# A change to a kernel

A Trainium2 kernel in raw Bass. Each change is traced through the code before it is run; then its result is given, and at the end why.

## The inputs

From the reference program:

~~~python
D_MODEL = 1024
BATCH = 1
SEQ = 256
DEPTH = 2
HEAD_DIM = 64
HEADS_PER_GROUP = 8
DILATION_GROUPS = ((128, 1), (512, 4), (2048, 16))
N_GROUPS = len(DILATION_GROUPS)
ATTN_WIDTH = N_GROUPS * HEADS_PER_GROUP * HEAD_DIM
ATTN_OUT_WIDTH = HEADS_PER_GROUP * HEAD_DIM
CONV_CH = D_MODEL
CONV_WIDTH = 31
D_FF = ((8 * D_MODEL // 3 + 255) // 256) * 256
IN_WIDTH = 3 * ATTN_WIDTH + 2 * CONV_CH + 2 * D_MODEL
ROPE_THETA = 10000.0
Q_BLOCK = 128
EPS = 1e-6
NEG = -1e30
RNN_WIDTH = 1024
RNN_BLOCKS = 16
RNN_CONV = 4
LRU_C = 8.0
NSA_HEADS = 16
NSA_KV_HEADS = 4
GQA_REP = NSA_HEADS // NSA_KV_HEADS
CMP_BLOCK = 32
CMP_STRIDE = 16
CMP_HIDDEN = 128
SLC_BLOCK = 64
SLC_TOPK = 4
WINDOW = 256
Q_CHUNK = 64
FORCE_BONUS = 1.0e4
ROPE_THETA_2 = 500000.0
ROPE_DIM = HEAD_DIM // 4
SC_WIDTH = D_MODEL
SC_CONV = 3
D_FF_2 = 2816
FFN_CONV = 3
NEG_2 = -1e30
AB_SPLITS = (RNN_WIDTH, RNN_WIDTH, NSA_HEADS * HEAD_DIM) + (NSA_KV_HEADS * HEAD_DIM,) * 6 + (3 * NSA_HEADS,)
def setup_inputs(seed=0):
    out = dict(first_inputs(seed))
    for name, value in second_inputs(seed + 1).items():
        if name != "x":
            out[name + "_2"] = value
    return out
def setup_inputs(seed=0):
    import zlib
    import numpy as np
    out = dict(_drawn_inputs(seed))
    spreads = {}
    factors = {'ffn1_norm': 2.679,
     'mix_norm': 3.199,
     'q_norm': 8.0,
     'k_norm': 8.0,
     'conv_ln_g': 2.694,
     'ffn2_norm': 3.201,
     'norm_ffn_post_2': 3.105,
     'lru_b_r_2': 8.0,
     'lru_b_i_2': 8.0,
     'cmp_pe_k_2': 45.493,
     'cmp_pe_v_2': 8.0,
     'sc_conv_b_2': 6.031,
     'ffn_conv_b_2': 3.492}
    for name, (base, spread) in spreads.items():
        noise = np.random.default_rng([zlib.crc32(name.encode()), seed]).standard_normal(out[name].shape)
        drawn = base * np.exp(spread * noise) if base else spread * noise
        out[name] = __import__('jax').numpy.asarray(drawn.astype(out[name].dtype))
    for name, factor in factors.items():
        out[name] = (out[name] * factor).astype(out[name].dtype)
    return out
~~~

## The kernel

This version passes the check below. Parts that the changes do not touch are left out, as marked.

~~~python
import math
from contextlib import ExitStack
import numpy as np
import concourse.bass as bass
from concourse import mybir
ALU = mybir.AluOpType
ACT = mybir.ActivationFunctionType
F32 = mybir.dt.float32
F32R = mybir.dt.float32r
X_AXIS = mybir.AxisListType.X
P = 128
D_MODEL = 1024
SEQ = 256
DEPTH = 2
KT = D_MODEL // P
TT = SEQ // P
D_FF = 2816
FT = D_FF // P
HD = 64
GROUPS = 3
GH = 8
GT = GH * HD // P
QT = GROUPS * GT
# ... lines 24 to 27 left out
NSA_HEADS = 16
NSA_KV = 4
# ... lines 30 to 39 left out
MOD_PARTS = 6
RAW = 6
MOD_BUF = 2
# ... lines 43 to 48 left out
class Count:
    def __init__(self):
        self.count, self.now, self.per, self.before = {}, None, {}, {}
    def next(self, sem, k=1):
        self.count[sem.name] = n = self.count.get(sem.name, 0) + k
        return n if self.now is None else self.now * self.per[sem.name] + n
    def last(self, sem):
        return self.count[sem.name]
    def skip(self, sem, k):
        self.count[sem.name] = self.count.get(sem.name, 0) + k
    def turn(self, i, per):
        self.now, self.per = i, {sem.name: k for sem, k in per}
        self.before = {name: self.count.get(name, 0) for name in self.per}
# ... lines 62 to 67 left out
def vector_columns():
    at, n = {}, 0
    for l in range(DEPTH):
        for name, width in (("ffn1_norm", KT), ("mix_norm", KT), ("ffn2_norm", KT), ("final_norm", KT),
                            ("b_in", 2 * QT + 4 * KT), ("q_gain", GROUPS), ("q_gain_swapped", GROUPS),
                            ("k_gain", GROUPS), ("k_gain_swapped", GROUPS), ("conv_w", KT * CONV_TAPS),
                            ("conv_b", KT), ("conv_ln_g", KT), ("conv_ln_b", KT), ("b_conv_proj", KT),
                            ("mod_b", MOD_PARTS * KT), ("mix_pre", KT), ("mix_post", KT), ("ffn_pre", KT),
# ... lines 76 to 79 left out
                        ("lam", KT), ("sc_conv_w", KT * SHORT_TAPS), ("sc_conv_b", KT), ("pe_k", CMP_BLOCK // 2),
                        ("pe_v", CMP_BLOCK // 2), ("wk2", P), ("wv2", HD)):
        at[name, 0] = n
        n += width
    return at, n
# ... lines 85 to 91 stand in the diff
                      ("cmp0", N_CMP), ("cmp1", N_CMP), ("seen0", 1), ("seen1", 1),
                      ("own_rep", NSA_REP)):
    TABLES[_name] = (N_TAB, _width)
    N_TAB += _width
NORM_TAB = P + 2
def residue_order():
    return np.arange(SEQ).reshape(SEQ // 4, 2, 2).transpose(1, 0, 2).reshape(-1)
def shape_tables():
    t = {}
    eye = np.eye(P, dtype=np.float64)
    t["identity"] = eye
    t["mean_all"] = np.full((P, P), 1.0 / D_MODEL)
    head = np.kron(np.eye(P // HD), np.ones((HD, HD)))
    t["mean_head"] = head / HD
    def rotation(half):
        r = np.zeros((HD, HD))
        for d in range(half):
            r[d + half, d] = -1.0
# ... lines 110 to 116 stand in the diff
        pick[par] = 1.0
        t[f"dup{par}"] = np.kron(pick, np.concatenate([np.eye(HD)] * 2, 1))
        t[f"rotdup{par}"] = np.kron(pick, np.concatenate([rot16] * 2, 1))
    pos = np.arange(SEQ, dtype=np.float32)
    inv = np.float32(10000.0) ** (-np.arange(0, HD, 2, dtype=np.float32) / np.float32(HD))
# ... lines 122 to 128 stand in the diff
    c, s = np.ones((HD, SEQ)), np.zeros((HD, SEQ))
    c[:2 * half] = np.tile(np.cos(ang).T, (2, 1))
    s[:2 * half] = np.tile(np.sin(ang).T, (2, 1))
    t["cos16"], t["sin16"] = np.tile(c, (2, 1)), np.tile(s, (2, 1))
    for q in range(TT):
        i = order[q * P:(q + 1) * P][:, None]
        own = order[q * P:(q + 1) * P][None, :]
        blocks = []
        for (window, dil), keys in zip(((128, 1), (512, 4), (2048, 16)), (order[None, :], own, own)):
            ok = ((i - keys) % dil == 0) & (np.abs(i - keys) // dil <= window // (2 * dil))
            blocks.append(np.where(ok, 0.0, NEG))
        t[f"mask{q}"] = np.concatenate(blocks, 1)
# ... lines 141 to 145 left out
    t["own_rep"] = np.kron(np.eye(NSA_REP), np.ones((CMP_ROOM, 1)))
    t["one"] = np.ones((P, 1))
    t["eps"] = np.full((P, 1), EPS)
    return np.concatenate([t[n] for n in TABLES], 1).astype(np.float32)
def build(nc, x_in, weights, vecs_in, tables_in, bv_in, mod_in, out):
    with ExitStack() as ctx:
        def sb(name, *shape, dt=F32):
            return ctx.enter_context(nc.sbuf_tensor(name, [P, *shape], dt))
        def sem(name):
            return ctx.enter_context(nc.semaphore(name))
# ... lines 156 to 174 left out
        mod_room = sb("mod_w_buf", MOD_BUF + 2, TILE)
        mod_w, mod_sum = mod_room[:, 0:MOD_BUF], mod_room[:, MOD_BUF:]
        modv = sb("modv", DEPTH, MOD_PARTS, KT)
# ... lines 178 to 198 left out
        qf = take(QT, SEQ)
        kf = take(QT, SEQ)
        vt = take(TT, QT * P)
        gates = take(2 * KT, SEQ)
        z_buf = take(2, 2 * SEQ)
# ... lines 204 to 209 stand in the diff
        head_roots = nmax[:, TT * GH:TT * GH + 8 * TT].rearrange("p (b k) -> p b k", b=2)
        used[0] = 0
        zk = take(2, 2 * SEQ)
        kcs = take(2, NSA_KV, SEQ)
        xpad = take(KT, RNN_TAPS - 1 + SEQ)
# ... lines 215 to 221 left out
        it = take(KT, SEQ)
# ... lines 223 to 246 left out
        bank = [ctx.enter_context(nc.psum_tensor(f"bank{i}", [P, 512], F32)) for i in range(8)]
        UP = 4
        def half(b, k):
            return bank[b][:, k * SEQ:(k + 1) * SEQ]
        def two(ap):
            return ap.rearrange("p (a b) -> p a b", a=2)
        def tab(name):
            at, width = TABLES[name]
            return tabs[:, at:at + width]
        def vec(name, l, k=0, width=1):
            at = VEC[name, l] + k
            return vecs[:, at:at + width]
# ... lines 259 to 262 left out
        def compression_operand(kind):
            name = ("pe_k", "pe_v")[kind]
            for t in range(2):
                at = t * (HALF_BLOCK + P)
                pe = vec(name, 0, t * HALF_BLOCK, HALF_BLOCK)
# ... lines 268 to 292 left out
        hid_ready = sem("hidden_tile_ready")
        down_full = sem("down_bank_full")
        v_bias_full = sem("v_bias_loaded")
        high_ready = sem("high_part_ready")
        h_high = sem("normed_tile_high_part_ready")
        hm_full = sem("head_mean_in_psum")
# ... lines 299 to 306 stand in the diff
        cmean_full = sem("conv_mean_in_psum")
        centred = sem("conv_centred")
        csq_ready = sem("conv_squares_ready")
        cvar_full = sem("conv_variance_in_psum")
        croot = sem("conv_root_ready")
        cnorm = sem("conv_normed")
# ... lines 313 to 341 left out
        mod_w_full = [sem(f"mod_weight_full{i}") for i in range(MOD_BUF)]
        mod_w_used = sem("mod_weight_used")
# ... lines 344 to 378 left out
        def _(sp):
# ... lines 380 to 393 left out
            for n in range(whole * RAW, N_TILES):
                sp.wait_ge(lo_ready[n % SPLIT], (n - RAW) // SPLIT + 1)
                sp.dma_start(w_raw[:, n % RAW, :], weights[n]).then_inc(w_full[n % RAW], 16)
            sp.wait_ge(out_ready, w.next(out_ready))
            sp.dma_start(out, x[:, :, :]).then_inc(out_done, 16)
# ... lines 399 to 408 stand in the diff
            state = {"tile": 0, "pair": 0, "mod": 0, "release": False}
            owed = [None, None]
            pe.wait_ge(x_loaded, w.next(x_loaded, 32))
            def mm(o, lhs, rhs, start=True, stop=True, sig=None, share=False):
                ins = pe.matmul(o, lhs, rhs, start=start, stop=stop, skip_group_check=share)
                if sig is not None:
                    ins.then_inc(sig, 1)
                elif state["release"]:
                    ins.then_inc(w_used, 1)
                    state["release"] = False
                return ins
# ... lines 420 to 427 left out
            def product(o, n, k, hi, lo, first, last, sig=None, share=False):
                at = slice(k * P, k * P + P)
                mm(o, w_hi[:, n, at], hi, first, False, share=share)
                mm(o, w_hi[:, n, at], lo, False, False, share=share)
                mm(o, w_lo[:, n, at], hi, False, last, sig, share)
# ... lines 433 to 439 left out
            def column(o, each=None, sig=None, order=range(KT), hi=h_hi, lo=h_lo):
                n = slot()
                for k, kt in enumerate(order):
                    if each is not None:
                        pe.wait_ge(each, w.next(each))
                    product(o, n, kt, hi[:, kt, :], lo[:, kt, :], k == 0, k == KT - 1,
                            sig if k == KT - 1 else None)
                slot_done()
            def normed_pair(b):
                tiles = [slot(), slot()]
                for c, n in enumerate(tiles):
                    for kt in range(KT):
# ... lines 452 to 454 left out
                        mm(half(b, c), w_hi[:, n, at], h_hi[:, kt, :], (c, kt) == (0, 0), False, share=True)
                        mm(half(b, c), w_lo[:, n, at], h_hi[:, kt, :], False, False, share=True)
                for c, n in enumerate(tiles):
                    for kt in range(KT):
                        if c == 0:
                            pe.wait_ge(h_ready, w.next(h_ready))
                        mm(half(b, c), w_hi[:, n, kt * P:kt * P + P], h_lo[:, kt, :], False, kt == KT - 1,
                           pair_full if c and kt == KT - 1 else None, share=True)
                    slot_done()
            def column_pair(each=None, frees="pair", order=range(KT), between=None):
# ... lines 465 to 468 left out
                column(half(b, 0), each, order=order)
                if between is not None:
                    between()
                column(half(b, 1), sig=pair_full, order=order)
            def mean_squares():
                for kt in range(KT):
                    pe.wait_ge(sq_ready, w.next(sq_ready))
                    mm(half(6, 0), tab("mean_all"), work[:, kt, :], kt == 0, kt == KT - 1,
# ... lines 477 to 501 left out
            def token_product(o, tok, kt, n, at, first, last, sig=None):
                mm(o, h_hi[:, kt, tok], w_hi[:, n, at], first, False, share=True)
                mm(o, h_lo[:, kt, tok], w_hi[:, n, at], False, False, share=True)
                mm(o, h_hi[:, kt, tok], w_lo[:, n, at], False, last, sig, share=True)
# ... lines 506 to 525 left out
            def turn(o, src, sig=None):
                ins = pe.transpose(o, src, tab("identity"))
                if sig is not None:
                    ins.then_inc(sig, 1)
            def first_mixer(l):
                if l == 0:
                    pe.wait_ge(tabs_loaded, w.next(tabs_loaded, 16))
                for m in range(KT):
                    column_pair(h_ready if m == 0 else None)
                def qk_stats(i):
# ... lines 536 to 549 stand in the diff
                        pe.wait_ge(qk_ready, w.next(qk_ready))
                    for c in range(2):
                        for qt in range(TT):
                            for par in range(2):
                                at = (c * TT + qt) * 2 + par
                                mm(bank[6][par * HD:(par + 1) * HD, (c * TT + qt) * P:(c * TT + qt + 1) * P],
                                   head_roots[:, i % 2, at:at + 1].broadcast_to([P, HD]), tab("identity"),
                                   sig=spread_full if (c, qt, par) == (1, TT - 1, 1) else None)
                for i in range(QT):
# ... lines 559 to 561 left out
                for i in range(QT // 2):
                    token_pair()
                    if i == 0:
                        spread_roots(QT - 2)
                        qk_stats(QT - 1)
# ... lines 567 to 573 stand in the diff
                    if u >= 2:
                        pe.wait_ge(smax, w.next(smax))
                    for g in range(GROUPS):
                        k0, k1 = (0, SEQ) if g == 0 else (qt * P, (qt + 1) * P)
                        at = 0 if g == 0 else SEQ + (g - 1) * P
                        mm(bank[u % 2][:, at:at + k1 - k0],
                           qf[p0:p0 + HD, g * GT + hd // 2, qt * P:(qt + 1) * P],
                           kf[p0:p0 + HD, g * GT + hd // 2, k0:k1], sig=sc_full if g == GROUPS - 1 else None)
# ... lines 582 to 586 left out
                def values(u):
                    hd, qt = u // TT, u % TT
                    pe.wait_ge(pt_ready, w.next(pt_ready))
                    for b, (tt, g) in enumerate(((0, 0), (1, 0), (qt, 1), (qt, 2))):
                        mm(bank[6 + qt][:, hd * HD:(hd + 1) * HD], probs_t[:, u % 2, b * P:(b + 1) * P],
# ... lines 592 to 594 left out
                for u in range(units + 2):
                    if u < units:
                        scores(u)
                    if u < UNIT_GATES:
                        if u % 2 == 0:
                            gate_bank = pair_bank()
                        column(half(gate_bank, u % 2), sig=pair_full if u % 2 else None)
# ... lines 602 to 614 left out
                for kt in range(KT):
                    mm(half(6, 0), tab("mean_all"), conv[:, kt, :], kt == 0, kt == KT - 1,
                       cmean_full if kt == KT - 1 else None)
                pe.wait_ge(ya_ready, w.next(ya_ready))
                for i in range(KT // 2):
# ... lines 620 to 626 left out
                    if i == 1:
                        pe.wait_ge(csq_ready, w.next(csq_ready))
                        for kt in range(KT):
                            mm(half(6, 1), tab("mean_all"), work[:, kt, :], kt == 0, kt == KT - 1,
                               cvar_full if kt == KT - 1 else None)
                column_pair(csplit, order=list(range(GT, KT)) + list(range(GT)))
                for i in range(1, KT // 2):
                    column_pair(order=list(range(GT, KT)) + list(range(GT)))
                for i in range(KT // 2):
                    column_pair(gmix_ready if i == 0 else None, res_pair)
            def mod_cols():
                part = state["mod"]
                state["mod"] += 1
                pe.wait_ge(mod_w_used, KT * (part + 1))
                release, state["release"] = state["release"], False
                for m in range(KT):
                    mm(bank[7][:, m:m + 1], mod_sum[:, part % 2, m * P:(m + 1) * P], tab("one"),
                       sig=mod_col_full if m == KT - 1 else None)
                state["release"] = release
            def recurrent_nsa_mixer():
# ... lines 647 to 650 left out
                for kind in range(2):
                    for g in range(NSA_KV):
                        mm(half(2 * kind + g // 2, g % 2), tab(f"dup{g % 2}"),
                           zk[:, kind, (g // 2) * SEQ:(g // 2 + 1) * SEQ],
                           sig=kdup_full if g == NSA_KV - 1 else None)
                column_pair()
                column_pair()
                def q_rotated(i):
                    if i >= 2:
                        pe.wait_ge(qrot_free, w.next(qrot_free))
                    mm(bank[6 + i % 2][:, :], tab("rot16"), qn[:, 2 * i:2 * i + 2, :].rearrange("p a b -> p (a b)"),
                       sig=qrot_full)
                def k_rotated(kind):
                    for g in range(NSA_KV):
                        src = zk[:, kind, (g // 2) * SEQ:(g // 2 + 1) * SEQ]
                        mm(half(g // 2, g % 2), tab(f"dup{g % 2}"), src)
                        mm(half(2 + g // 2, g % 2), tab(f"rotdup{g % 2}"), src,
                           sig=kr_full if g == NSA_KV - 1 else None)
# ... lines 669 to 711 left out
                mm(bank[6][:, 0:NSA_KV * N_CMP], vec("wk2", 0, 0, P), hk)
                pe.wait_ge(hrep_ready, w.next(hrep_ready))
                for g in range(NSA_KV):
                    mm(bank[6][:, HD + g * HD:HD + (g + 1) * HD], hrep[:, g].rearrange("p a b -> p (a b)"),
                       vec("wv2", 0, 0, HD), sig=cmp_full if g == NSA_KV - 1 else None)
# ... lines 717 to 720 left out
                for qt in range(TT):
                    for par in range(2):
                        for k in range(NSA_HEADS // 2):
                            hd = 2 * k + par
                            g, p0 = hd // NSA_REP, HD * par
                            mm(bank[par][:, k * CMP_ROOM:k * CMP_ROOM + N_CMP], q_half(qn, hd, qt),
                               kcmp[p0:p0 + HD, g * N_CMP:(g + 1) * N_CMP],
                               sig=cs_full if (par, k) == (1, NSA_HEADS // 2 - 1) else None)
# ... lines 729 to 737 left out
                    for g in range(NSA_KV):
                        mm(half(6 + g // 2, g % 2), pct[:, g * P:(g + 1) * P],
                           v4[:, g].rearrange("p a b -> p (a b)"), sig=co_full if g == NSA_KV - 1 else None)
                pe.wait_ge(co_free, w.next(co_free))
                def scores(u):
# ... lines 743 to 746 left out
                    for br in range(2):
                        mm(bank[u % 2][:, br * length:(br + 1) * length], q_half(qr, hd, qt),
                           kr[p0:p0 + HD, br, hd // NSA_REP, 0:length], sig=sc_full if br else None)
# ... lines 750 to 755 left out
                def values(u):
# ... lines 757 to 762 left out
                    for br in range(2):
                        for kt in range(qt + 1):
                            at = (r * 2 + br) * HD
                            mm(bank[6 + lot % 2][:, at:at + HD],
# ... lines 767 to 800 left out
            for l in range(DEPTH):
# ... lines 802 to 810 left out
            for l in range(DEPTH):
# ... lines 812 to 817 left out
            assert state["mod"] == DEPTH * MOD_PARTS
            assert state["tile"] == N_TILES, (state["tile"], N_TILES)
        @block.scalar
        def _(act):
# ... lines 822 to 824 left out
            def first_vectors():
                act_f(c_act[:, :], vec("c", 0, 0, KT), ACT.Silu).then_inc(c_ready, 1)
# ... lines 827 to 836 left out
            def next_pair(tiles=2, wait=True):
# ... lines 838 to 841 left out
                else:
                    w.skip(pair_full, 1)
# ... lines 844 to 846 left out
            def squares(src, ready):
# ... lines 848 to 852 left out
                act_f(rinv[:, :], half(6, 0), ACT.Sqrt, bias=tab("eps")).then_inc(root_ready, 1)
            def norm(ready, shift):
                squares(x, ready)
                for kt in range(KT):
                    act.wait_ge(scaled, w.next(scaled))
                    act_f(h_hi[:, kt, :], work[:, kt, :], ACT.Identity,
                          bias=shift[:, kt:kt + 1] if shift is not None else 0.0).then_inc(h_high, 1)
                w.skip(h_ready, KT)
# ... lines 861 to 898 left out
            def first_mixer(l):
# ... lines 900 to 902 left out
                for m in range(KT):
                    b, _ = next_pair()
                    act_f(gate_a[:, m % 2, :], half(b, 1), ACT.Sigmoid,
                          bias=vec("b_in", l, KT + m)).then_inc(gate_ready, 1)
                    high_parts(state["tile"] + 2)
                def head_root(i):
                    act.wait_ge(hm_full, w.next(hm_full))
                    act_f(head_roots[:, i % 2, :], bank[2][:, 4 * TT * (i % 2):4 * TT * (i % 2 + 1)], ACT.Sqrt,
                          bias=tab("eps")).then_inc(hm_root, 1)
                for i in range(QT):
                    b, free = next_pair()
                    if i >= 1:
                        head_root(i - 1)
                    high_parts(state["tile"] + 2)
                    if i >= 2:
# ... lines 918 to 924 stand in the diff
                for i in range(QT // 2):
                    next_pair(wait=False)
                    if i == 0:
                        head_root(QT - 1)
                high_parts(state["tile"] + 2)
                def exponential(u):
                    act_f(probs[:, u % 2, :], scores_s[:, u % 2, :], ACT.Exp, bias=nmax[:, u:u + 1], scale=-1.0,
                          accum_out=rsum[:, u:u + 1]).then_inc(p_ready, 1)
                def gate_columns(u):
# ... lines 934 to 937 left out
                    if u % 2:
                        b, free = next_pair(0)
                        for c in range(2):
                            ins = act_f(gates[:, u - 1 + c, :], half(b, c), ACT.Identity,
                                        bias=vec("b_in", l, 2 * KT + 2 * QT + u - 1 + c))
                        ins.then_inc(free, 1)
                def gate_pair(i):
                    b, free = next_pair()
                    for c in range(2):
                        ins = act_f(gates[:, 2 * i + c, :], half(b, c), ACT.Sigmoid,
                                    bias=vec("b_in", l, 2 * KT + 2 * QT + 2 * i + c))
                    ins.then_inc(free, 1)
                def conv_silu(kt):
                    act.wait_ge(cnorm, w.next(cnorm))
                    act_f(work[:, kt, :].rearrange("p (h a l) -> p h a l", h=2, l=2),
                          conv[:, kt, :].rearrange("p (a h l) -> p h a l", h=2, l=2), ACT.Silu,
                          scale=vec("conv_ln_g", l, kt), bias=vec("conv_ln_b", l, kt)).then_inc(csilu, 1)
# ... lines 955 to 964 left out
                for i in range(KT // 2):
# ... lines 966 to 969 left out
                    if i == 1:
                        act.wait_ge(cvar_full, w.next(cvar_full))
                        act_f(rinv[:, :], half(6, 1), ACT.Sqrt, bias=tab("eps")).then_inc(croot, 1)
# ... lines 973 to 989 left out
            def recurrent_nsa_mixer():
# ... lines 991 to 995 left out
                for i in range(4):
                    b, free = next_pair()
                    act_f(qn[:, 2 * i:2 * i + 2, :], two(bank[b][:, :]), ACT.Copy).then_inc(free, 1)
# ... lines 999 to 1007 left out
                for m in range(KT):
# ... lines 1009 to 1011 left out
                    act_f(th[:, m, :], half(b, 0), ACT.Sigmoid, bias=vec("b_r", 0, m)).then_inc(act_link, 1)
                    act_f(it[:, m, :], half(b, 1), ACT.Sigmoid, bias=vec("b_i", 0, m)).then_inc(free, 1)
# ... lines 1014 to 1021 left out
                act_f(glog, two(bank[b][:, :])[:, :, 0:3 * NSA_HEADS], ACT.Sigmoid).then_inc(free, 1)
# ... lines 1023 to 1029 left out
                act_f(vsw[:, 0, :, :], two(bank[b][:, :]), ACT.Copy).then_inc(free, 1)
# ... lines 1031 to 1036 left out
                act_f(vsw[:, 1, :, :], two(bank[b][:, :]), ACT.Copy).then_inc(free, 1)
# ... lines 1038 to 1044 left out
                def gelu_input(i, func=ACT.Copy):
                    b, free = next_pair()
                    act_f(gg[:, 2 * i:2 * i + 2, :], two(bank[b][:, :]), func).then_inc(free, 1)
# ... lines 1048 to 1057 left out
                for kind in range(2):
                    at = kind * SEQ + (N_CMP + 1) * NSA_KV
                    ins = act_f(hb[:, kind:kind + 1], bank[3][:, at:at + 1], ACT.Identity,
                                bias=tiny[:, 6, kind:kind + 1])
                ins.then_inc(act_link, 1)
                act.wait_ge(act_link, w.next(act_link))
                for kind, o, ready in ((0, hk, hk_ready), (1, hv, hv_ready)):
                    at = kind * SEQ + NSA_KV
                    src = bank[3][:, at:at + NSA_KV * N_CMP].rearrange("p (n g) -> p g n", g=NSA_KV)
                    act_f(o.rearrange("p (g n) -> p g n", g=NSA_KV), src, ACT.Gelu_apprx_tanh,
                          bias=hb[:, kind:kind + 1]).then_inc(ready, 1)
# ... lines 1069 to 1077 left out
                def exponentials(u):
                    length = (u // NSA_HEADS + 1) * P
                    for br in range(2):
                        k = 2 * u + br
                        ins = act_f(p2[:, u % 2, br * length:(br + 1) * length],
                                    s2[:, u % 2, br * length:(br + 1) * length], ACT.Exp, bias=nmax[:, k:k + 1],
                                    scale=-1.0, accum_out=rsum[:, k:k + 1])
                    ins.then_inc(p_ready, 1)
                def rnn_columns(u):
# ... lines 1087 to 1090 left out
                    if u in RNN_UNITS:
# ... lines 1092 to 1094 left out
                        if k % 2:
                            b, free = next_pair(0)
                            act_f(yrnn_out[:, k - 1:k + 1, :], two(bank[b][:, :]), ACT.Copy).then_inc(free, 1)
# ... lines 1098 to 1115 left out
            for l in range(DEPTH):
# ... lines 1117 to 1133 left out
            for l in range(DEPTH):
                act.wait_ge(mod_ready, w.next(mod_ready, MOD_PARTS))
# ... lines 1136 to 1142 left out
        def _(dve):
# ... lines 1144 to 1146 left out
            def first_vectors():
                lam = vec("lam", 0, 0, KT)
# ... lines 1149 to 1185 left out
            def next_pair(tiles=2, wait=True):
# ... lines 1187 to 1189 left out
                else:
                    w.skip(pair_full, 1)
# ... lines 1192 to 1201 left out
            def norm(gain, shift=None):
# ... lines 1203 to 1205 left out
                for kt in range(KT):
                    v.scalar_tensor_tensor(work[:, kt, :], x[:, kt, :], gain[:, kt:kt + 1], rinv[:, :],
# ... lines 1208 to 1210 left out
            def final_norm(l):
                gain = vec("final_norm", l, 0, KT)
# ... lines 1213 to 1215 left out
                for kt in range(KT):
                    o = x if l == 0 else work
                    ins = v.scalar_tensor_tensor(o[:, kt, :], x[:, kt, :], gain[:, kt:kt + 1], rinv[:, :],
# ... lines 1219 to 1221 left out
            def split_low(raw, done):
                for kt in range(KT):
                    if kt % 2 == 0:
                        dve.wait_ge(high_ready, w.next(high_ready))
                    v.tensor_tensor(h_lo[:, kt, :], raw[:, kt, :], h_hi[:, kt, :].bitcast(F32), ALU.subtract
                                    ).then_inc(done, 1)
            def add_normed(gain, done):
# ... lines 1229 to 1231 left out
                for kt in range(KT):
                    ins = v.scalar_tensor_tensor(work[:, kt, :], y[:, kt, :], gain[:, kt:kt + 1], rinv[:, :],
# ... lines 1234 to 1236 left out
                for kt in range(0, KT, 2):
                    ins = v.tensor_tensor(x[:, kt:kt + 2, :], x[:, kt:kt + 2, :], work[:, kt:kt + 2, :], ALU.add)
                    if done is x_ready or kt == KT - 2:
                        ins.then_inc(done, 1)
# ... lines 1241 to 1262 left out
            def ffn_steps(l=None):
# ... lines 1264 to 1292 left out
                w.skip(pair_full, FT)
                state["pair"] += FT
                for b in range(4):
                    dve.wait_ge(down_full, w.next(down_full))
                    if l is None:
                        v.scalar_tensor_tensor(x[:, 2 * b:2 * b + 2, :], two(bank[b][:, :]), 0.5,
                                               x[:, 2 * b:2 * b + 2, :], ALU.mult, ALU.add).then_inc(x_ready, 1)
                    else:
                        v.tensor_copy(y[:, 2 * b:2 * b + 2, :], two(bank[b][:, :])).then_inc(y_down, 1)
            def depthwise(taps, src, dst, weight, bias):
                for m0 in range(0, KT, 2):
                    v.memset(tiny[:, 7, :], 0.0).then_inc(dve_link, 1)
                    dve.wait_ge(dve_link, w.next(dve_link))
                    for k in range(taps):
                        for m in (m0, m0 + 1):
# ... lines 1308 to 1311 left out
                            if k == 0:
                                ins = v.tensor_scalar(dst[:, m, :], src[:, m, k:k + SEQ], tap, bias(m),
# ... lines 1314 to 1320 left out
            def first_mixer(l):
                if l == 0:
                    dve.wait_ge(tabs_loaded, w.next(tabs_loaded, 16))
                norm(vec("mix_norm", l, 0, KT))
                v.memset(upad[:, :, 0:CONV_PAD], 0.0)
                v.memset(upad[:, :, CONV_PAD + SEQ:], 0.0)
                steps = depthwise(CONV_TAPS, upad, conv, lambda m, k: vec("conv_w", l, m * CONV_TAPS + k),
                                  lambda m: vec("conv_b", l, m))
# ... lines 1329 to 1331 left out
                for m in range(KT):
# ... lines 1333 to 1335 left out
                    for r in range(2):
                        at = slice(r * P, (r + 1) * P)
                        ins = v.scalar_tensor_tensor(
                            tokens[:, r], half(b, 0)[:, at].rearrange("p (a l) -> p a l", l=2), vec("b_in", l, m),
# ... lines 1340 to 1348 left out
                def q_or_k(i):
                    gain, g = "q" if i < QT // 2 else "k", (2 * i % QT) // GT
                    z, t2, root = z_buf[:, i % 2, :], sq_buf[:, i % 2, :], head_roots[:, i % 2, :]
                    dve.wait_ge(hm_root, w.next(hm_root))
                    v.reciprocal(root, root).then_inc(head_recip, 1)
# ... lines 1354 to 1361 stand in the diff
                    dve.wait_ge(dve_link, w.next(dve_link))
                    v.tensor_tensor(z, z, t2, ALU.add).then_inc(dve_link, 1)
                def scale_heads(i):
                    dst, t0 = (qf if i < QT // 2 else kf), 2 * i % QT
                    dve.wait_ge(dve_link, w.next(dve_link))
                    dve.wait_ge(spread_full, w.next(spread_full))
                    v.tensor_tensor(dst[:, t0:t0 + 2, :], two(bank[6][:, :]), two(z_buf[:, i % 2, :]), ALU.mult
                                    ).then_inc(qk_ready, 1)
                w.skip(pair_full, QT)
                state["pair"] += QT
                advance()
                for i in range(QT):
# ... lines 1374 to 1377 left out
                for i in range(QT // 2):
                    b, free = next_pair(2 if i else 0)
                    v.tensor_tensor(vt[:, :, i * SEQ:(i + 1) * SEQ], two(bank[b][:, :]),
# ... lines 1381 to 1384 left out
                    if i == 1:
                        scale_heads(QT - 1)
                for u in range(units):
                    dve.wait_ge(sc_full, w.next(sc_full))
                    qt = u % TT
                    v.tensor_tensor_reduce(scores_s[:, u % 2, :], bank[u % 2][:, :], tab(f"mask{qt}"), -SCALE, -4.0 * NEG,
# ... lines 1391 to 1394 left out
                w.skip(pair_full, UNIT_GATES // 2)
# ... lines 1396 to 1426 left out
                for i in range(KT // 2):
                    b, free = next_pair(1)
                    v.tensor_tensor(gmix[:, 2 * i:2 * i + 2, :], two(bank[b][:, :]), gates[:, 2 * i:2 * i + 2, :],
# ... lines 1430 to 1441 left out
                for i in range(KT // 2):
                    b, free = next_pair()
                    t = sq_buf[:, i % 2, :]
                    for c in range(2):
                        m = 2 * i + c
                        ins = v.scalar_tensor_tensor(t[:, c * SEQ:(c + 1) * SEQ], half(b, c), vec("b_conv_proj", l, m),
# ... lines 1448 to 1452 left out
                    v.tensor_tensor(gmix[:, 2 * i:2 * i + 2, :], gmix[:, 2 * i:2 * i + 2, :], two(t), ALU.add
                                    ).then_inc(gmix_sum, 1)
                split_low(gmix, gmix_ready)
                for i in range(KT // 2):
                    b, _ = next_pair()
                    v.tensor_tensor(x[:, 2 * i:2 * i + 2, :], two(bank[b][:, :]), x[:, 2 * i:2 * i + 2, :], ALU.add
                                    ).then_inc(res_pair, 1)
            def mod_tiles(count):
                for _ in range(count):
# ... lines 1462 to 1466 left out
                    else:
                        dve.wait_ge(mod_w_used, n)
                    dve.wait_ge(mod_w_full[n % MOD_BUF], w.next(mod_w_full[n % MOD_BUF], 16))
                    o, src, c = mod_sum[:, part % 2, :], mod_w[:, n % MOD_BUF, :], c_act[:, kt:kt + 1]
# ... lines 1471 to 1474 left out
                    ins.then_inc(mod_w_used, 1)
            def mod_vector():
                l, part = divmod(state["part"], MOD_PARTS)
# ... lines 1478 to 1481 left out
                v.tensor_tensor(o, bank[7][:, 0:KT], vec("mod_b", l, part * KT, KT), ALU.add
                                ).then_inc(dve_link if name else mod_ready, 1)
                if name:
                    dve.wait_ge(dve_link, w.next(dve_link))
                    v.scalar_tensor_tensor(o, o, 1.0, vec(name, l, 0, KT), ALU.add, ALU.mult).then_inc(mod_ready, 1)
            def recurrent_nsa_mixer():
# ... lines 1488 to 1490 left out
                def xr_pair(i):
                    b, free = next_pair()
                    v.tensor_copy(xpad[:, 2 * i:2 * i + 2, RNN_TAPS - 1:], two(bank[b][:, :])).then_inc(free, 1)
                xr_pair(0)
                xr_pair(1)
                for kind in range(2):
                    dve.wait_ge(kdup_full, w.next(kdup_full))
                    for b in range(2):
                        src = two(bank[2 * kind + b][:, :])
# ... lines 1500 to 1504 left out
                steps = depthwise(RNN_TAPS, xpad, xc, lambda m, k: vec("rnn_conv_w", 0, m * RNN_TAPS + k),
                                  lambda m: vec("rnn_conv_b", 0, m))
                def rotate_q(i):
                    dve.wait_ge(qrot_full, w.next(qrot_full))
                    t = two(rtmp[:, i % 2, :])
                    v.tensor_tensor(t, two(bank[6 + i % 2][:, :]), rows(tab("sin16"), 2), ALU.mult).then_inc(qrot_free, 1)
                    v.tensor_tensor(qr[:, 2 * i:2 * i + 2, :], qn[:, 2 * i:2 * i + 2, :], rows(tab("cos16"), 2),
# ... lines 1512 to 1530 left out
                def rotate_k(kind):
                    dve.wait_ge(kr_full, w.next(kr_full))
                    for b in range(2):
                        t = two(rtmp[:, b, :])
                        o = kr[:, kind, 2 * b:2 * b + 2, :]
                        v.tensor_tensor(t, two(bank[2 + b][:, :]), rows(tab("sin16"), 2), ALU.mult)
                        v.tensor_tensor(o, two(bank[b][:, :]), rows(tab("cos16"), 2), ALU.mult).then_inc(dve_link, 1)
# ... lines 1538 to 1596 left out
                for g in range(NSA_KV):
                    src = bank[6][:, HD + g * HD:HD + (g + 1) * HD]
                    ins = v.tensor_tensor(v4[:, g], rows(src, NSA_REP), cols(tab("own_rep"), HD), ALU.mult)
                ins.then_inc(cmp_ready, 1)
                for qt in range(TT):
                    dve.wait_ge(cs_full, w.next(cs_full))
                    by_parity = scc.rearrange("p (h par) n -> p par h n", par=2)
                    for par in range(2):
                        src = bank[par][:, 0:NSA_HEADS // 2 * CMP_ROOM].rearrange(
                            "p (h n) -> p h n", n=CMP_ROOM)[:, :, 0:N_CMP]
                        ins = v.scalar_tensor_tensor(by_parity[:, par], src, SCALE,
                                                     rows(tab(f"cmp{qt}"), NSA_HEADS // 2), ALU.mult, ALU.add)
# ... lines 1609 to 1622 left out
                    v.scalar_tensor_tensor(rc, rc, tab(f"seen{qt}"), gate, ALU.mult, ALU.mult).then_inc(dve_link, 1)
# ... lines 1624 to 1653 left out
                for u in range(nsa_units):
# ... lines 1655 to 1658 left out
                    for br in range(2):
                        v.tensor_tensor_reduce(s[:, br], bank[u % 2][:, br * length:(br + 1) * length],
                                               tab(f"causal{qt}"), -SCALE, -4.0 * NEG, ALU.add, ALU.min,
# ... lines 1662 to 1678 left out
                w.skip(pair_full, KT // 2)
# ... lines 1680 to 1688 left out
                for i in range(KT // 2):
                    b, _ = next_pair()
                    v.tensor_tensor(y[:, 2 * i:2 * i + 2, :], two(bank[b][:, :]), yrnn_out[:, 2 * i:2 * i + 2, :],
                                    ALU.add).then_inc(y_pair, 1)
                state["pair"] += 1
            def short_conv_mixer():
# ... lines 1695 to 1700 left out
                steps = depthwise(SHORT_TAPS, vpad, vconv, lambda m, k: vec("sc_conv_w", 0, m * SHORT_TAPS + k),
                                  lambda m: vec("sc_conv_b", 0, m))
                next(steps)
                for i in range(KT // 2):
# ... lines 1705 to 1707 left out
                    v.tensor_tensor(vconv[:, 2 * i:2 * i + 2, :], vconv[:, 2 * i:2 * i + 2, :], two(bank[b][:, :]),
                                    ALU.mult).then_inc(vc_sum, 1)
                split_low(vconv, bgv_ready)
                for i in range(KT // 2):
                    b, _ = next_pair()
                    v.tensor_copy(y[:, 2 * i:2 * i + 2, :], two(bank[b][:, :])).then_inc(y_pair, 1)
            dve.wait_ge(x_loaded, w.next(x_loaded, 32))
            dve.wait_ge(vecs_loaded, w.next(vecs_loaded, 16))
            for l in range(DEPTH):
                norm(vec("ffn1_norm", l, 0, KT))
# ... lines 1718 to 1722 left out
                norm(vec("ffn2_norm", l, 0, KT))
# ... lines 1724 to 1726 left out
            for l in range(DEPTH):
                dve.wait_ge(mod_ready, w.next(mod_ready, MOD_PARTS))
# ... lines 1729 to 1736 left out
                add_normed(modv[:, l, 5, :], x_ready if l < DEPTH - 1 else out_ready)
# ... lines 1738 to 1743 left out
def weight_tiles(a):
# ... lines 1745 to 1754 left out
    for l in range(DEPTH):
# ... lines 1756 to 1758 left out
        qk = 2 * QT * P
        v1 = 3 * QT * P
# ... lines 1761 to 1771 left out
    for l in range(DEPTH):
# ... lines 1773 to 1808 left out
    return np.concatenate(lots)
def vector_table(a):
# ... lines 1811 to 1813 left out
    def columns(v):
        return v.reshape(-1, P).T
# ... lines 1816 to 1818 left out
    for l in range(DEPTH):
# ... lines 1820 to 1822 left out
        b = columns(a["b_in"][l])
        v1 = 3 * QT
        put("b_in", l, np.concatenate([b[:, v1:v1 + 2 * KT], b[:, :2 * QT], b[:, v1 + 2 * KT:]], 1))
        for name in ("q", "k"):
            g = a[name + "_norm"][l]
            swapped = g.reshape(GROUPS, 2, HD // 2)[:, ::-1].reshape(GROUPS, HD)
            put(name + "_gain", l, np.concatenate([g, g], 1).T)
            put(name + "_gain_swapped", l, np.concatenate([swapped, swapped], 1).T)
# ... lines 1831 to 1845 left out
    put("pe_k", 0, a["cmp_pe_k_2"][0].reshape(CMP_BLOCK // 2, P).T)
    put("pe_v", 0, a["cmp_pe_v_2"][0].reshape(CMP_BLOCK // 2, P).T)
    put("wk2", 0, np.concatenate([a["cmp_wk2_2"][0]] * 2, 1))
    put("wv2", 0, a["cmp_wv2_2"][0])
    return t
def kernel(**inputs):
# ... lines 1852 to 1854 left out
    v0 = 2 * QT * P
    v_bias = a["b_in"][:, v0:v0 + QT * P]
    arrays = {
        "x_fm": a["x"][0].T[:, residue_order()].reshape(KT, P, SEQ).transpose(1, 0, 2),
# ... lines 1859 to 1861 left out
        "v_bias": np.broadcast_to(v_bias[:, None, :], (DEPTH, P, QT * P)),
        "mod_w": a["mod_w_2"].reshape(DEPTH, KT, P, MOD_PARTS, TILE).transpose(0, 3, 1, 2, 4).reshape(-1, P, TILE),
# ... lines 1864 to 1870 left out
    return result.transpose(1, 0, 2).reshape(D_MODEL, SEQ).T.reshape(1, SEQ, D_MODEL)
~~~

## The check

Each version is built for the chip and then run in the instruction-level simulator with its race detector on. The run must end, and the outputs must be finite and agree with the reference within bounds. A version can fail by a data race, a semaphore race, a deadlock, NaN or inf, wrong values, a read of memory that it has not written, or a refusal by the build. The simulator fills memory that was never written with NaN and refuses most reads of bytes that still belong to an earlier tile.

## Change 1, to the kernel above

~~~diff
--- before.py
+++ after.py
@@ -85,7 +85,7 @@
 VEC, N_VEC = vector_columns()
 TABLES, N_TAB = {}, 0
 for _name, _width in (("mean_all", P), ("one", 1), ("eps", 1),
-                      ("identity", P), ("mean_head", P), ("rot", P), ("rot16", P),
+                      ("identity", P), ("mean_head", P), ("rot16", P),
                       ("dup0", P), ("dup1", P), ("rotdup0", P), ("rotdup1", P),
                       ("cos", SEQ), ("sin", SEQ), ("cos16", SEQ), ("sin16", SEQ),
                       ("mask0", 4 * P), ("mask1", 4 * P), ("causal0", P), ("causal1", 2 * P),
@@ -110,7 +110,6 @@
             r[d, d + half] = 1.0
         return r
     rot, rot16 = rotation(HD // 2), rotation(HD // 8)
-    t["rot"] = np.kron(np.eye(2), rot)
     t["rot16"] = np.kron(np.eye(2), rot16)
     for par in range(2):
         pick = np.zeros((2, 1))
@@ -122,7 +121,7 @@
     ang = (pos[:, None] * inv[None, :]).astype(np.float32).astype(np.float64)
     order = residue_order()
     t["cos"] = np.tile(np.cos(ang).T, (4, 1))[:, order]
-    t["sin"] = np.tile(np.sin(ang).T, (4, 1))[:, order]
+    t["sin"] = np.tile(np.concatenate([-np.sin(ang).T, np.sin(ang).T]), (2, 1))[:, order]
     half = HD // 8
     inv = np.power(np.float32(500000.0), -np.arange(half, dtype=np.float32) / np.float32(half))
     ang = (pos[:, None] * inv[None, :]).astype(np.float32).astype(np.float64)
@@ -204,6 +203,7 @@
         sq_buf = take(2, 2 * SEQ)
         root_buf = take(2, 2 * SEQ)
         v_bias = work_row[:, 0:QT * P]
+        z_swapped = mod_sum[:, 0, :].rearrange("p (a b) -> p a b", a=2)
         probs, scores_s, probs_t = sq_buf, root_buf, z_buf
         y_tm = kf[:, 0:GT, :].rearrange("p a b -> p (a b)").rearrange("p (a b) -> p a b", a=TT)
         gmix = qf[:, 0:KT, :]
@@ -299,8 +299,9 @@
         hm_root = sem("head_root_ready")
         head_recip = sem("head_reciprocal_root_ready")
         spread_full = sem("head_roots_spread_in_psum")
-        rot_full = sem("rotated_in_psum")
-        rot_free = sem("rotation_bank_free")
+        z_ready = sem("projected_heads_ready")
+        halves_full = sem("swapped_halves_full")
+        rot_free = sem("swapped_halves_taken")
         qk_ready = sem("q_or_k_pair_ready")
         conv_link = sem("conv_tap_added")
         conv_ready = sem("convolution_ready")
@@ -399,10 +400,24 @@
             sp.wait_ge(out_done, w.next(out_done, 16))
         @block.gpsimd
         def _(pool):
-            for n in range(DEPTH * MOD_PARTS * KT):
-                if n >= MOD_BUF:
-                    pool.wait_ge(mod_w_used, n - MOD_BUF + 1)
-                pool.dma_start(mod_w[:, n % MOD_BUF, :], mod_in[n]).then_inc(mod_w_full[n % MOD_BUF], 16)
+            half_head = HD // 2
+            per_ffn = MOD_PARTS * KT // 2
+            for stage in range(2 * DEPTH):
+                for n in range(stage * per_ffn, (stage + 1) * per_ffn):
+                    if n >= MOD_BUF:
+                        pool.wait_ge(mod_w_used, n - MOD_BUF + 1)
+                    pool.dma_start(mod_w[:, n % MOD_BUF, :], mod_in[n]).then_inc(mod_w_full[n % MOD_BUF], 16)
+                if stage % 2:
+                    continue
+                for i in range(QT):
+                    done = stage // 2 * QT + i
+                    pool.wait_ge(z_ready, done + 1)
+                    if done >= 2:
+                        pool.wait_ge(rot_free, done - 1)
+                    for q in range(4):
+                        to, fro = q * half_head, (q ^ 1) * half_head
+                        pool.dma_start(z_swapped[to:to + half_head, i % 2, :], z_buf[fro:fro + half_head, i % 2, :]
+                                       ).then_inc(halves_full, 16)
         @block.tensor
         def _(pe):
             w = Count()
@@ -536,14 +551,11 @@
                     k = i % 2
                     pe.wait_ge(owed[k], w.next(owed[k]))
                     owed[k] = None
-                    if i >= 1:
-                        pe.wait_ge(rot_free, w.next(rot_free))
                     for c in range(2):
                         for qt in range(TT):
                             at = 4 * TT * (i % 2) + (c * TT + qt) * 2
                             mm(bank[2][:, at:at + 2], sq_buf[:, i % 2, c * SEQ + qt * P:c * SEQ + (qt + 1) * P],
                                tab("mean_head")[:, 0:P:HD], sig=hm_full if (c, qt) == (1, TT - 1) else None)
-                    mm(bank[7][:, :], tab("rot"), z_buf[:, i % 2, :], sig=rot_full)
                 def spread_roots(i):
                     pe.wait_ge(head_recip, w.next(head_recip))
                     if i >= 1:
@@ -567,7 +579,6 @@
                     if i == 1:
                         spread_roots(QT - 1)
                 pe.wait_ge(qk_ready, w.next(qk_ready))
-                w.skip(rot_free, 1)
                 def scores(u):
                     hd, qt = u // TT, u % TT
                     p0 = HD * (hd % 2)
@@ -918,7 +929,10 @@
                         act.wait_ge(qk_ready, w.next(qk_ready))
                     for c in range(2):
                         bias = vec("b_in", l, 2 * KT + 2 * i + c)
-                        act_f(z_buf[:, i % 2, c * SEQ:(c + 1) * SEQ], half(b, c), ACT.Identity, bias=bias)
+                        ins = act_f(z_buf[:, i % 2, c * SEQ:(c + 1) * SEQ], half(b, c), ACT.Identity, bias=bias)
+                    ins.then_inc(z_ready, 1)
+                    for c in range(2):
+                        bias = vec("b_in", l, 2 * KT + 2 * i + c)
                         ins = act_f(sq_buf[:, i % 2, c * SEQ:(c + 1) * SEQ], half(b, c), ACT.Square, bias=bias)
                     ins.then_inc(free, 1)
                 w.skip(qk_ready, 2)
@@ -1354,8 +1368,8 @@
                     if i >= 1:
                         scale_heads(i - 1)
                     low_parts(state["tile"] + 2)
-                    dve.wait_ge(rot_full, w.next(rot_full))
-                    v.scalar_tensor_tensor(two(t2), two(bank[7][:, :]), vec(gain + "_gain_swapped", l, g),
+                    dve.wait_ge(halves_full, w.next(halves_full, 64))
+                    v.scalar_tensor_tensor(two(t2), two(z_swapped[:, i % 2, :]), vec(gain + "_gain_swapped", l, g),
                                            rows(tab("sin"), 2), ALU.mult, ALU.mult).then_inc(rot_free, 1)
                     v.scalar_tensor_tensor(two(z), two(z), vec(gain + "_gain", l, g), rows(tab("cos"), 2),
                                            ALU.mult, ALU.mult).then_inc(dve_link, 1)
~~~

### Trace

1. The diff, in order.
   - `TABLES`: "rot" is dropped, so later offsets shift by P columns.
   - `shape_tables`: `t["rot"]` is removed, and `t["sin"]` gets signed half rows.
   - Buffers: `z_swapped` is a view of `mod_sum[:, 0, :]`.
   - Semaphores: `rot_full` is gone; `z_ready` and `halves_full` are new; `rot_free` stays.
   - gpsimd: weight loads are split into four stages. After stages 0 and 2, four DMAs per pair copy swapped half-heads from `z_buf` to `z_swapped`.
   - PE: the rotation matmul into bank 7, its `rot_free` wait and the `w.skip(rot_free, 1)` are removed.
   - ACT: both Identity writes now come first, with `z_ready` on the second; then the two Squares.
   - DVE: waits `halves_full` by 64 and reads `z_swapped[:, i % 2, :]` in place of bank 7.

2. Tables. Names and arrays are joined by `np.concatenate([t[n] for n in TABLES], 1)`, so both deletions agree. The printed code has one other mention of "rot", the deleted matmul. `rot16` keeps its own entry.

3. Is the rotation the same arithmetic? `r[d + half, d] = -1.0` and `r[d, d + half] = 1.0`, used as lhsT, give out[d] = -z[d+32] and out[d+32] = z[d]. The copy has q=0: to 0, from 32; q=1: to 32, from 0; q=2: to 64, from 96; q=3: to 96, from 64. The new sin is -sin for 32 rows then +sin for 32 rows, tiled twice: 128 rows. The bias was already in z in both versions, and the swapped gain is unchanged. The values agree.

4. Shapes. `z_buf = take(2, 2 * SEQ)` is [128, 2, 512]. `mod_sum` rows have TILE columns; `mod_sum[:, part % 2, m * P:(m + 1) * P]` with m to 7 shows at least 1024, and `(p a b) a=2` gives 512 each. Each DMA moves 32 partitions by 512 fp32, same dtype, SBUF to SBUF, with partitions in dim 0. That is legal for a DMA issued from GpSimd. The DVE instruction now has SBUF inputs all starting at partition 0, so the quadrant rule is met.

5. Does the ACT order protect z? `z_ready` rides on the second Identity, after the first on the same engine. The Trainium skill (PSUM page) says the ScalarE queue is strict FIFO, so the increment follows both writes. For i >= 2 ACT first waits `qk_ready`, which follows `scale_heads(i-2)` on DVE, which follows the DVE wait on the copies of pair i-2. The rewrite of `z_buf` is therefore ordered if that DVE wait truly means the copies are done.

6. Is the reuse of `z_swapped` slots ordered? QT = 12. Pool at done=2 waits `rot_free` >= 1, at done=7 waits 6, at done=11 waits 10. DVE increments `rot_free` once per pair, on the instruction that reads the slot. In layer 1, done=12 waits 11 and done=13 waits 12; at done=23 it waits 22. The final value is 24 and nobody needs more. Slot reuse closes on `pool.wait_ge(rot_free, done - 1)`.

7. Do modulation sums still live in `mod_sum[:, 0]`? per_ffn = 6*8/2 = 24 tiles, so stage 0 holds parts 0, 1, 2, and part 2 uses row 0. PE reads it in `mod_cols`, and DVE's `mod_vector` then reads bank 7. Where these calls stand in the layer is left out, so the order against the first copy cannot be settled from printed lines. Later DVE rewrites of row 0 (part 4) come after the DVE's own reads of `z_swapped`. Nothing printed shows a fault.

8. Can the pool stall? Stage 0 ends with n=23 waiting `mod_w_used` >= 22, then z_ready 1. Tiles 24 on are held until pair 11's copies are issued. If the FFN before the mixer consumes 24 tiles, as the name per_ffn says, no engine needs tile 24 before the mixer. That `mod_tiles` call is left out. In the mixer, ACT for i >= 2 waits on qk_ready of pair i-2, which needs copies of i-2 only; no cycle appears.

9. PE removals. `qk_stats` keeps the wait on `owed[k]`, so `sq_buf` is complete. Its bank 2 columns alternate by `i % 2`. Overwriting them at i=2 after the ACT read of pair 0: before, `rot_free` also gave an order here. Now `owed[0]` for i=2 comes from ACT's Square of pair 2, and ACT ran `head_root(1)`, hence `head_root(0)`, before it. That read is ordered. DVE's write of t2 into `sq_buf` waits `hm_root`, which follows the matmuls via `hm_full`.

10. Now `halves_full`. The four DMAs of pair 0 add 16 each, reaching 64. DVE waits `w.next(halves_full, 64)`: 64, 128, then 448 at i=6 and 768 at i=11 of the first layer. Can pair 1's copies be in flight before pair 0's have landed? For done=1 the pool waits only `z_ready` >= 2, because `done >= 2` is false. It never waits on `halves_full`.

11. Is `z_ready` = 2 perhaps ordered behind pair 0's copies through another engine? ACT at i=1 runs `next_pair()`, `head_root(0)`, `high_parts`, then the Identities. `head_root(0)` waits `hm_full`, from PE matmuls that need only `owed[0]`. No printed line ties that to `halves_full`. The `qk_ready` wait starts at i=2. So pair 1 may be issued with pair 0 unfinished.

12. Does queue order save it? The Trainium skill (DMA page) says DMAs through one engine or queue are not ordered in completion, and that two in-flight DMAs sharing a semaphore let a later one's early increments fill an earlier one's count. It asks for one semaphore per in-flight slot. Here 64 can be reached by, for instance, 48 from pair 0 and 16 from pair 1. DVE then reads `z_swapped[:, 0, :]` with a quarter not landed, and `v.scalar_tensor_tensor(two(z), ...)` may overwrite `z_buf` under a copy still reading it.

13. A middle trip: pool at done=6 waits z_ready 7 and rot_free 5. `rot_free` 5 shows DVE past pair 4, not that pair 5's copies landed. z_ready 7 needs `qk_ready` of pair 4 only. So pairs 5 and 6 overlap as well, against the wait for 384. The other streams use a semaphore per slot: `mod_w_full[n % MOD_BUF]`, `w_full[n % RAW]`; `halves_full` is one for two slots.

14. Weighing. The arithmetic, shapes and slot reuse hold. The certain structural fault is that the first `halves_full` wait, for 64, can be met by increments of pair 0's or pair 1's DMAs, with nothing ordering them. This exists in the program's order whatever the timing, so the detector can meet it in the first mixer. The data race on `z_swapped` and `z_buf` is its consequence and ranks second. The unprinted modulation order ranks last. The forecast is a semaphore race on `halves_full`.

Verdict before the run: it fails with a semaphore race (chance of passing: 10 in 100).

### Result

The version failed with a semaphore race.

~~~text
SemaphoreRace: Pool (I-184) increments semaphore 141:swapped_halves_full from 64 to 80 and is not ordered after DVE (I-15567)'s wait for it >= 64, which can be met by Pool (I-179) (incremented it to 16), Pool (I-180) (incremented it to 32), Pool (I-181) (incremented it to 48), Pool (I-182) (incremented it to 64) and also by Pool (I-180) (incremented it to 32), Pool (I-181) (incremented it to 48), Pool (I-182) (incremented it to 64) and this update: on hardware the wait may pass after either.
~~~

## Trying a fix

Steps 10 to 13 found it. Semaphore 141 serves both slots: I-179 to I-182 bring it to 64, and the next copy's increment to 80 is unordered after DVE I-15567's wait for 64. Each slot needs its own count, since `rot_free` already orders reuse within one slot.

~~~diff
--- before.py
+++ after.py
@@ -301,5 +301,5 @@
         spread_full = sem("head_roots_spread_in_psum")
         z_ready = sem("projected_heads_ready")
-        halves_full = sem("swapped_halves_full")
+        halves_full = [sem(f"swapped_halves_full{i}") for i in range(2)]
         rot_free = sem("swapped_halves_taken")
         qk_ready = sem("q_or_k_pair_ready")
@@ -418,5 +418,5 @@
                         to, fro = q * half_head, (q ^ 1) * half_head
                         pool.dma_start(z_swapped[to:to + half_head, i % 2, :], z_buf[fro:fro + half_head, i % 2, :]
-                                       ).then_inc(halves_full, 16)
+                                       ).then_inc(halves_full[i % 2], 16)
         @block.tensor
         def _(pe):
@@ -1369,5 +1369,5 @@
                         scale_heads(i - 1)
                     low_parts(state["tile"] + 2)
-                    dve.wait_ge(halves_full, w.next(halves_full, 64))
+                    dve.wait_ge(halves_full[i % 2], w.next(halves_full[i % 2], 64))
                     v.scalar_tensor_tensor(two(t2), two(z_swapped[:, i % 2, :]), vec(gain + "_gain_swapped", l, g),
                                            rows(tab("sin"), 2), ALU.mult, ALU.mult).then_inc(rot_free, 1)
~~~

Each slot's count now rises by 64 per pair, six times a layer. Pair i+2's copies wait for `rot_free` i+1, signalled after the DVE wait on pair i, so no uncounted increment can meet that wait; layer 1 starts on slot 0 again, and because QT is even the slots go on alternating. One more semaphore is used. The remaining risk is the left-out modulation order around `mod_sum` row 0; its printed waits make a second fault unlikely. Chance of passing: 87 in 100.

The patched version passed the check.

The pass confirms that one count per slot removes the semaphore race; the patched version was not run on a chip. The patch cures the fault: the copies of two neighbouring pairs may still overlap, and nothing of the change is given up but one more semaphore. All three hunks ran together, so none is proven alone. The forecast's view of `mod_sum` row 0 guessed at left-out lines; the check reported no fault there.

## Why change 1 failed

The rule is the message's: no update that the wait did not count may be able to stand in for one that it did. An increment that the wait did not count is safe when it is ordered after the wait, or after the increments that the wait counted. The increment to 80 was ordered after neither. The DMA skill page states the same hazard for in-flight DMAs that share a semaphore.

Before the change, PE waited `rot_free` from `i >= 1`, so each `rot_full` increment after the first followed the DVE wait for the previous one.

A chip could be harmed too: the page reports stale reads from early completions filling the count. Here DVE could read part of `z_swapped` before it landed (not run).

The trace in hindsight. The forecast was right. Step 10 decided it, and step 12 gave the arithmetic, which is the message's own alternative; both hold. Step 13's later overlap of pairs 5 and 6 recounts correctly: the wait of pair 5 is 6 × 64 = 384. Steps 7 and 8 rested on left-out lines for the modulation calls; the patched version leaves those lines alone and passes, so the doubts are closed for the simulator, not the chip. The race on `z_swapped` and `z_buf`, which step 14 ranks second, was not reported; it would be a consequence of the early wait, and the patched version removes its cause.

To carry over. When a change sends DMAs into two alternating slots, check whether the next slot's increments are ordered after the consumer's wait for the previous slot, or after the increments which that wait counts. If they are ordered after neither, one shared completion semaphore is unsafe: add such an order, or give each slot its own semaphore and keep the reuse of a slot ordered, as `rot_free` does here.
